# A change to a kernel

A Trainium2 kernel in raw Bass. Each change is traced through the code before it is run; then its result is given, and at the end why.

## The inputs

From the reference program:

~~~python
D_MODEL = 1024
BATCH = 1
SEQ = 256
DEPTH = 1
DEC_BATCH = 8
DEC_SEQ = 1
PAST_LEN = 2048
PAGE_SIZE = 128
GLA_HEADS = 4
GLA_KEY_WIDTH = D_MODEL // 2
GLA_VAL_WIDTH = D_MODEL
GLA_DK = GLA_KEY_WIDTH // GLA_HEADS
GLA_DV = GLA_VAL_WIDTH // GLA_HEADS
GLA_GATE_RANK = 16
GLA_GATE_TAU = 16.0
GLA_CHUNK = 64
RG_WIDTH = D_MODEL
RG_BLOCKS = 8
RG_BLOCK_W = RG_WIDTH // RG_BLOCKS
CONV_W = 4
RG_C = 8.0
N_BRANCH = 2
N_IN = 2 * GLA_KEY_WIDTH + 2 * GLA_VAL_WIDTH + GLA_GATE_RANK + RG_WIDTH + N_BRANCH * D_MODEL
N_EXPERTS = 32
TOP_K = 4
D_EXPERT = D_MODEL
SWIGLU_LIMIT = 7.0
SWIGLU_ALPHA = 1.702
MOE_BLOCK = 128
DEEPNORM_ALPHA = (2.0 * DEPTH) ** 0.25
DEEPNORM_BETA = (8.0 * DEPTH) ** -0.25
LN_EPS = 1e-5
kernel_name = 'gla_rglru_moe_deepnorm_step'
~~~

The reference program's inputs, by name, type and shape:

~~~text
x_prompt: float32 [1, 256, 1024]
x_sample: float32 [8, 1, 1024]
state_gla: float32 [1, 8, 4, 128, 256]
state_rglru: float32 [1, 8, 1024]
state_conv: float32 [1, 8, 3, 1024]
ln1_g: float32 [1, 1024]
ln1_b: float32 [1, 1024]
w_in: float32 [1, 1024, 6160]
gla_w_a2: float32 [1, 16, 512]
gla_b_a: float32 [1, 512]
gla_norm_g: float32 [1, 1024]
rg_conv_w: float32 [1, 4, 1024]
rg_conv_b: float32 [1, 1024]
rg_w_a: float32 [1, 8, 128, 128]
rg_b_a: float32 [1, 1024]
rg_w_x: float32 [1, 8, 128, 128]
rg_b_x: float32 [1, 1024]
rg_lambda: float32 [1, 1024]
b_merge: float32 [1, 2048]
w_branch: float32 [1, 2, 1024, 1024]
w_o: float32 [1, 1024, 1024]
ln2_g: float32 [1, 1024]
ln2_b: float32 [1, 1024]
router_w: float32 [1, 1024, 32]
router_b: float32 [1, 32]
moe_w_gu: float32 [1, 32, 1024, 2048]
moe_b_gu: float32 [1, 32, 2048]
moe_w_down: float32 [1, 32, 1024, 1024]
moe_b_down: float32 [1, 32, 1024]
~~~

## The kernel

This version passes the check below. Parts that the changes do not touch are left out, as marked.

~~~python
from contextlib import ExitStack
import concourse.bass as bass
from concourse import mybir
F32 = mybir.dt.float32
BF16 = mybir.dt.bfloat16
F32R = mybir.dt.float32r
I32 = mybir.dt.int32
ALU = mybir.AluOpType
ACT = mybir.ActivationFunctionType
AX_X = mybir.AxisListType.X
P = 128
D = 1024
NB = D // P
SEQ, DEC = 256, 8
T = SEQ + DEC
H, DK, DV = 4, 128, 256
CH = 64
NCH = SEQ // CH
RANK = 16
CW = 4
CIN = CW - 1 + SEQ + DEC * CW
COUT = CIN - (CW - 1)
E = 32
SPLITS = 3
CAP = 64
PAIRS = E // 2
PASSES = -(-T // CAP)
F = D
ALPHA = 2.0 ** 0.25
EPS = 1e-5
LIMIT, SWISH = 7.0, 1.702
TILES = [(0, P), (P, P), (2 * P, DEC)]
NT = len(TILES)
FAR = 4096.0
WCOL = 256
SLOT = NB * T
PACK = {}
# ... lines 38 to 43 left out
NPACK = _at
OUT_CONVP, OUT_CONVS, OUT_HP, OUT_HS = 0, 24, 24 + 192, 24 + 192 + 8
NOUT = OUT_HS + NB * DEC
# ... lines 47 to 60 left out
def build(nc, xT, w_in, w_branch, w_o, gla_w_a2, rg_w_a, rg_w_x, state_gla, pack, b_gu, ln1_g, ln1_b, ln2_g, ln2_b,
# ... lines 62 to 67 left out
    m0 = xr0 + D
    tiles = []
    def add_tiles(name, matrix, col, blocks):
        for b in range(0, blocks, 2):
            tiles.append((name, b, matrix, col + b * P))
# ... lines 73 to 84 left out
    NSPLIT = len(split_jobs)
    NX = NSPLIT - 3 * NB
    split_of = {n: p for p, n in enumerate(split_jobs)}
    with ExitStack() as ctx:
        def sb(name, shape, dt=F32):
            return ctx.enter_context(nc.sbuf_tensor(name, shape, dt))
        def ps(name, shape):
            return ctx.enter_context(nc.psum_tensor(name, shape, F32))
        def sem(name):
            return ctx.enter_context(nc.semaphore(name))
# ... lines 95 to 101 left out
        WB = NB * P
# ... lines 103 to 109 left out
        def slot(i, first=0, size=SLOT):
            return arena[:, i * SLOT + first:i * SLOT + first + size]
        def blocks(ap, n):
            return ap.rearrange("p (n t) -> p n t", n=n)
        HALF = H * T
# ... lines 115 to 132 left out
        qe = blocks(slot(4, 0, HALF), H)
        ke = blocks(slot(4, HALF, HALF), H)
        gT = blocks(slot(6), NB)
        vtok = slot(0, 0, NT * D).rearrange("p (t n) -> p t n", t=NT)
        kdt = slot(2, 0, NT * H * DK).rearrange("p (t n) -> p t n", t=NT)
        scs = slot(2, NT * H * DK, 8 * CH).rearrange("p (g t) -> p g t", t=CH)
        otok = slot(8, 0, NT * D).rearrange("p (t n) -> p t n", t=NT)
        mgla = blocks(slot(3), NB)
        mrg = blocks(slot(5), NB)
# ... lines 142 to 152 left out
        HF = F // 2
# ... lines 154 to 163 left out
                       slot(2, D + HF, HF).bitcast(BF16)])
        b3 = slot(1, 1024, F).bitcast(BF16)[0:3 * E, :]
        braw = gu_w[0:3 * E, 4, :]
        y2 = slot(0, 0, NT * D).rearrange("p (t n) -> p t n", t=NT)
        consts = sb("consts", [P, NPACK])
        def con(name):
            a, w = PACK[name]
            return consts[:, a:a + w]
        conv_w, conv_b = blocks(con("conv_w"), NB), con("conv_b")
        router_w = blocks(con("router_w"), NB)
        ident = sb("ident", [P, P])
        before = sb("before", [P, P])
        ones = sb("ones", [P, P])
        causal = sb("causal", [P, CH])
        keep = sb("keep", [P, T])
        iota = sb("iota", [P, CAP])
        low_w = sb("low_w", [P, NB, RANK])
        a2 = sb("a2", [RANK, H * DK])
        lowT = sb("lowT", [RANK, T])
        rb = sb("rb", [P, E])
        Sg = sb("Sg", [P, H, DV])
        vdec = vtok[0:64, 2, 0:2 * DV]
        kdec = kdt[0:64, 2, 0:2 * DK]
        odec = otok[:, 2, 0:DV]
        km = slot(9, 1088, 4 * DK)[0:64, :].rearrange("p (a n) -> p a n", a=2)
        dmask = sb("dmask", [64, DEC])
        rest = [ytok[:, 0, :], ytok[:, 1, :], Sg[:, :, :].rearrange("p h v -> p (h v)")]
        ebl = sb("ebl", [P, H, NCH])
        ebd = sb("ebd", [P, H, DEC])
        qd = keep[:, 0:H * DEC * DEC].rearrange("p (h b c) -> p h b c", h=H, b=DEC)
        sp_ = sb("sp_", [P, 5, NB])
        st = sb("st", [P, NT, H, 6])
        mv = sb("mv", [P, NT, H, 2])
        rs = sb("rs", [P, 2, NT * H])
        st1 = sb("st1", [P, NT, 2, 6])
        mv1 = sb("mv1", [P, NT, 2])
        rs1 = sb("rs1", [P, 2, NT])
        outs = sb("outs", [P, NOUT])
        lg = sb("lg", [P, NT, E])
        mx = sb("mx", [P, NT, 8])
        eq = sb("eq", [P, NT, E])
        cum = sb("cum", [P, NT, E])
        cum2 = sb("cum2", [P, NT, E])
        sel = sb("sel", [P, NT, E])
        ex = sb("ex", [P, NT, E])
        red = sb("red", [P, 4, NT])
# ... lines 210 to 214 left out
        NRX = (PASSES + 1) * E
# ... lines 216 to 222 left out
        pool4 = ps("pool4", [P, 4, 512])
        ub = ps("ub", [P, 2, 512])
        ob = ps("ob", [P, 2, 512])
        GATE, UP, DOWN, ACTT = (pool4[:, i, :] for i in range(4))
        GATH, SCAT, SCAT2 = ub, ob, ub
        last_bank = [ub[:, 0, :], ub[:, 1, :], ob[:, 1, :], pool4[:, 2, :], pool4[:, 3, :], ob[:, 0, :]]
        tile_in = [sem(f"tile_in{i}") for i in range(4)]
        filled = [sem(f"filled{i}") for i in range(4)]
        drained = [sem(f"drained{i}") for i in range(4)]
        x_hi, x_lo, w_hi, w_lo_first, w_lo = (sem(n) for n in ("x_hi", "x_lo", "w_hi", "w_lo_first", "w_lo"))
        b_rest = sem("b_rest")
        x_again = sem("x_again")
        x_landed, pack_in, low_in, a2_in, gate_in = (sem(n) for n in ("x_landed", "pack_in", "low_in", "a2_in", "gate_in"))
        ln_in, ln2_in, rb_in, bdn_in = (sem(n) for n in ("ln_in", "ln2_in", "rb_in", "bdn_in"))
        dst_in = [sem(f"dst_in{i}") for i in range(4)]
        dst_out = [sem(f"dst_out{i}") for i in range(4)]
        stored = sem("stored")
        stored_early = sem("stored_early")
        pool_c = sem("pool_c")
        dve = sem("dve_step")
        act = sem("act_step")
        conv_done, rg_exp, rg_root, rg_rooted, rg_done = (sem(n) for n in ("conv_done", "rg_exp", "rg_root", "rg_rooted", "rg_done"))
        z_abs, z_min, z_ln, b_done, b_exp, gla_in = (sem(n) for n in ("z_abs", "z_min", "z_ln", "b_done", "b_exp", "gla_in"))
        gsig = sem("gsig")
        o_full, o_read, u_full, s_done = (sem(n) for n in ("o_full", "o_read", "u_full", "s_done"))
        km_done, d_full, d_done, od_full, od_sb = (sem(n) for n in ("km_done", "d_full", "d_done", "od_full", "od_sb"))
        od_clear = sem("od_clear")
        o_var, o_std, o_norm = (sem(n) for n in ("o_var", "o_std", "o_norm"))
        y_var, y_std, y_norm, x1_done = (sem(n) for n in ("y_var", "y_std", "y_norm", "x1_done"))
        lg_done, ex_done, sel_done, flag_done = (sem(n) for n in ("lg_done", "ex_done", "sel_done", "flag_done"))
        small_done = sem("small_done")
        gu_in = [sem(f"gu_in{k}") for k in range(NB)]
        dn_in = [sem(f"dn_in{k}") for k in range(NB)]
        gu_used, dn_used = sem("gu_used"), sem("dn_used")
        braw_in, b3_step, oh_ready = sem("braw_in"), sem("b3_step"), sem("oh_ready")
        eo_last, xp_hi, xp_mid, xp_lo, xp_r1, xp_r2 = (
            sem(n) for n in ("eo_last", "xp_hi", "xp_mid", "xp_lo", "xp_r1", "xp_r2"))
        eo_zero, x1_small, xp_zero, xp_r1_small = (sem(n) for n in ("eo_zero", "x1_small", "xp_zero", "xp_r1_small"))
        lgt_full, lgt_read = sem("lgt_full"), sem("lgt_read")
        swt_last, last_full, scat_last = (sem(n) for n in ("swt_last", "last_full", "scat_last"))
        act_tr, actt_ready = sem("act_tr"), sem("actt_ready")
        picked, wpicked = sem("picked"), sem("wpicked")
        gath_done, xg_ready = sem("gath_done"), sem("xg_ready")
        gu_read, gclip, sig_done, act_ready = (sem(n) for n in ("gu_read", "gclip", "sig_done", "act_ready"))
        eo_ready, scat_done, scat_read = (sem(n) for n in ("eo_ready", "scat_done", "scat_read"))
        moe_done, fin_full, fin_read, y2_var, y2_std, y2_done, tail = (
            sem(n) for n in ("moe_done", "fin_full", "fin_read", "y2_var", "y2_std", "y2_done", "tail_step"))
        def bank(name):
            return pool4[:, job[name] % 4, :]
        def open_job(eng, name):
            i = job[name]
            if i >= 4:
                eng.wait_ge(drained[i % 4], i // 4)
        def wait_filled(eng, name):
            eng.wait_ge(filled[job[name] % 4], job[name] // 4 + 1)
        def wait_drained(eng, name):
            eng.wait_ge(drained[job[name] % 4], job[name] // 4 + 1)
        fl = lambda name: filled[job[name] % 4]
        dr = lambda name: drained[job[name] % 4]
        def raw_block(p):
            i, half = tile_of[split_jobs[p]]
            return ring[:, i % 4, :, half * P:(half + 1) * P]
        def wait_raw(eng, p):
            i = tile_of[split_jobs[p]][0]
            eng.wait_ge(tile_in[i % 4], 16 * (i // 4 + 1))
        class Steps:
            def __init__(self, eng, s):
                self.eng, self.s, self.n, self.base = eng, s, 0, 0
            def done(self, ins):
                ins.then_inc(self.s, 1)
                self.n += 1
            def settle(self):
                self.eng.wait_ge(self.s, self.base + self.n)
        def moe_loops(eng, body):
            with eng.Fori(0, PAIRS) as pair:
                body(pair, pair)
            eng.wait_ge(flag_done, 1)
            over = eng.value_load(flag[0:1, 0:1], min_val=0, max_val=1)
            with eng.If(over == 1):
                with eng.Fori(1, PASSES) as turn:
                    with eng.Fori(0, PAIRS) as pair:
                        body(turn * PAIRS + pair, pair)
        block = ctx.enter_context(nc.Block())
        @block.sync
        def _(sp):
# ... lines 308 to 329 left out
            for i in range(4):
                sp.wait_ge(dst_out[i], 32)
            def body(it, pair):
                for j in range(2):
                    n = it * 2 + j
                    for k in range(NB):
                        sp.wait_ge(gu_used, n * NB + k + 1)
                        sp.dma_start(gu_w[:, k, :], w_gu[0, bass.ds(pair * 2 + j, 1), k * P:(k + 1) * P, :]
                                     .rearrange("e p n -> (e p) n")).then_inc(gu_in[k], 16)
                    for k in range(NB):
                        sp.wait_ge(dn_used, n * NB + k + 1)
                        sp.dma_start(dn_w[:, k, :], w_down[0, bass.ds(pair * 2 + j, 1), k * P:(k + 1) * P, :]
                                     .rearrange("e p n -> (e p) n")).then_inc(dn_in[k], 16)
# ... lines 343 to 349 left out
        def _(pool):
            g = nc.gpsimd
            g.memset(ident[:, :], 0.0).then_inc(pool_c, 1)
            g.memset(ones[:, :], 1.0).then_inc(pool_c, 1)
            g.memset(keep[:, :], 1.0).then_inc(pool_c, 1)
            g.iota(iota[:, :], pattern=[[1, CAP]], base=0, channel_multiplier=0,
                   allow_small_or_imprecise_dtypes=True).then_inc(pool_c, 1)
            pool.wait_ge(pool_c, 4)
            g.affine_select(out=ident[:, :], in_=ident[:, :], compare_op=ALU.not_equal, fill=1.0, base=0,
# ... lines 359 to 366 left out
            pool.wait_ge(pool_c, 8)
            g.memset(keep[:, 0:SEQ:CH], 0.0).then_inc(pool_c, 1)
            g.memset(keep[:, SEQ:T], 0.0).then_inc(pool_c, 1)
            for part in range(3):
                pool.wait_ge(pool_c, 10 + part)
                g.iota(which[part * E:(part + 1) * E, :], pattern=[[0, CAP]], base=0, channel_multiplier=1,
                       allow_small_or_imprecise_dtypes=True).then_inc(pool_c, 1)
            pool.wait_ge(pool_c, 13)
            g.iota(eid[:, 0:E], pattern=[[1, E]], base=0, channel_multiplier=0,
                   allow_small_or_imprecise_dtypes=True).then_inc(pool_c, 1)
            pool.wait_ge(pool_c, 14)
            g.memset(eid[:, E:E + 1], 0.0).then_inc(pool_c, 1)
            def low_part(p):
                pool.wait_ge(w_hi, p + 1)
                if p > 2:
                    pool.wait_ge(w_lo, p - 2)
                g.tensor_tensor(wl[p % SPLITS][:, :, :], raw_block(p), wh[p % SPLITS][:, :, :], ALU.subtract
                                ).then_inc(w_lo, 1)
# ... lines 385 to 392 left out
            def state_load(b):
                i = b % 4
                pool.wait_ge(dst_out[i], 16)
                pool.dma_start(dstate[i].rearrange("p (h v) -> p h v", h=H),
                               state_gla[0, b].rearrange("h p v -> p h v")).then_inc(dst_in[i], 16)
# ... lines 398 to 413 left out
            low_part(NX + 3)
            pool.wait_ge(s_done, NCH * H)
            pool.dma_start(gla_prompt[0, 0].rearrange("h p v -> p h v"), Sg[:, :, :]).then_inc(stored_early, 16)
            pool.wait_ge(small_done, 4)
            pool.dma_start(small, outs[:, :]).then_inc(stored_early, 16)
# ... lines 419 to 454 left out
        def _(pe):
            mm = nc.tensor.matmul
            def project(name, stage=0):
                p = split_of[name]
                pe.wait_ge(w_hi, p + 1)
                pe.wait_ge(*((w_lo_first, p + 1) if p < 2 else (w_lo, p - 1)))
                open_job(pe, name)
                h, l = wh[p % SPLITS], wl[p % SPLITS]
                for k in range(NB):
                    if name in ("xr0", "b10", "b00", "wo0"):
                        pe.wait_ge(x_lo, stage * NB + k + 1)
                    for w, x in ((h, xh[:, k, :]), (h, xl[k]), (l, xh[:, k, :])):
                        last = mm(bank(name)[:, 0:T], w[:, k, :], x, start=(k == 0 and w is h and x is not xl[k]),
                                  stop=(k == NB - 1 and w is l))
                last.then_inc(fl(name), 1)
            def turn(name, pieces):
                open_job(pe, name)
                for out, in_ in pieces:
                    rows = in_.shape[0]
                    last = nc.tensor.transpose(out, in_, ident[0:rows, 0:rows])
                last.then_inc(fl(name), 1)
            for n in range(NB):
                project(f"xr{n}")
            pe.wait_ge(x_landed, 16)
            open_job(pe, "low")
            pe.wait_ge(low_in, 16)
            for k in range(NB):
                last = mm(bank("low")[0:RANK, 0:T], low_w[:, k, :], x_raw[:, k, :], start=(k == 0), stop=(k == NB - 1))
            last.then_inc(fl("low"), 1)
            for n in range(H):
                project(f"k{n}")
            pe.wait_ge(gate_in, 32)
            for n in range(NB):
                pe.wait_ge(conv_done, n + 1)
                for w, name in enumerate((f"r{n}", f"i{n}")):
                    open_job(pe, name)
                    mm(bank(name)[:, 0:T], gate_w[:, w, n, :], xc[:, n, :], start=True, stop=True).then_inc(fl(name), 1)
            for n in range(H):
                project(f"q{n}")
            for n in range(NB):
                project(f"v{n}")
            wait_drained(pe, "low")
            pe.wait_ge(a2_in, 16)
            for h in range(H):
                open_job(pe, f"z{h}")
                mm(bank(f"z{h}")[:, 0:T], a2[:, h * DK:(h + 1) * DK], lowT[:, :], start=True, stop=True
                   ).then_inc(fl(f"z{h}"), 1)
            for n in range(NB):
                project(f"g{n}")
            pe.wait_ge(pool_c, 10)
            for n in range(NB):
                wait_drained(pe, f"v{n}")
            for t, (first, rows) in enumerate(TILES[:2]):
                for s in range(2):
                    name = f"vt{t}{s}"
                    turn(name, [(bank(name)[0:rows, c * P:(c + 1) * P], vT[:, 4 * s + c, first:first + rows])
                                for c in range(4)])
            def turn_decode(name, pieces):
                open_job(pe, name)
                for j, col, in_ in pieces:
                    last = mm(bank(name)[32 * j:32 * j + DEC, col:col + P], in_, ident[:, :], start=True, stop=True)
                last.then_inc(fl(name), 1)
            turn_decode("vd", [(h % 2, h // 2 * DV + c * P, vT[:, 2 * h + c, SEQ:T])
                               for h in (0, 2, 1, 3) for c in range(2)])
            pe.wait_ge(gla_in, 4)
            for t, (first, rows) in enumerate(TILES[:2]):
                name = f"kt{t}"
                turn(name, [(bank(name)[0:rows, h * DK:(h + 1) * DK], kd[:, h, first:first + rows]) for h in range(H)])
            turn_decode("kd", [(h % 2, h // 2 * DK, kd[:, h, SEQ:T]) for h in (0, 2, 1, 3)])
            open_job(pe, "sc")
            for c in range(NCH):
                p0, cols = (c % 2) * CH, slice(c * CH, (c + 1) * CH)
                for h in range(H):
                    g = 2 * h + c // 2
                    last = mm(bank("sc")[p0:p0 + CH, g * CH:(g + 1) * CH], ke[:, h, cols], qe[:, h, cols],
                              start=True, stop=True)
            last.then_inc(fl("sc"), 1)
            def chunk(c):
                t, p0, cols = c // 2, (c % 2) * CH, slice(c * CH, (c + 1) * CH)
                rows = slice(p0, p0 + CH)
                if c == 2:
                    pe.wait_ge(o_read, 1)
                for h in range(H):
                    out = ob[rows, h // 2, (h % 2) * DV:(h % 2 + 1) * DV]
                    if c:
                        pe.wait_ge(s_done, (c - 1) * H + h + 1)
                    last = mm(out, scs[rows, 2 * h + t, :], vtok[rows, t, h * DV:(h + 1) * DV],
                              start=True, stop=(c == 0))
                    if c:
                        last = mm(out, qe[:, h, cols], Sg[:, h, :], start=False, stop=True)
                last.then_inc(o_full, 1)
                for h in range(H):
                    if c and h % 2 == 0:
                        pe.wait_ge(s_done, (c - 1) * H + h + 2)
                    last = mm(ub[:, h // 2, (h % 2) * DV:(h % 2 + 1) * DV], kdt[rows, t, h * DK:(h + 1) * DK],
                              vtok[rows, t, h * DV:(h + 1) * DV], start=True, stop=True)
                    if h % 2:
                        last.then_inc(u_full, 1)
            for name in [f"vt{t}{s}" for t in range(2) for s in range(2)] + ["vd", "kt0", "kt1", "kd", "sc"]:
                wait_drained(pe, name)
            for c in range(NCH):
                chunk(c)
                project(f"m{2 * c}")
                project(f"m{2 * c + 1}")
            pe.wait_ge(o_read, 2)
            for b in range(DEC):
                pe.wait_ge(km_done, b + 1)
                pe.wait_ge(s_done, NCH * H)
                if b:
                    pe.wait_ge(d_done, b)
                for h in range(H):
                    j, c = h % 2, h // 2
                    last = mm(ub[:, j, c * DV:(c + 1) * DV], km[32 * j:32 * j + DEC, b % 2, c * DK:(c + 1) * DK],
                              vdec[32 * j:32 * j + DEC, c * DV:(c + 1) * DV], start=True, stop=True)
                last.then_inc(d_full, 1)
                project(f"m{NB + b}")
                pe.wait_ge(d_done, b + 1)
                for h in range(H):
                    last = mm(ob[32 * h:32 * h + DEC, 0, 0:DV], qd[:, h, b, :],
                              dstate[b % 4][:, h * DV:(h + 1) * DV], start=(b == 0), stop=True,
                              skip_group_check=True)
                last.then_inc(od_full, 1)
            pe.wait_ge(rg_done, 2)
            for n in range(NB):
                project(f"b1{n}", 1)
            pe.wait_ge(o_norm, NT)
            for n in range(NB):
                name = f"ot{n}"
                h, c = n // 2, n % 2
                open_job(pe, name)
                for t, (first, rows) in enumerate(TILES[:2]):
                    nc.tensor.transpose(bank(name)[:, first:first + rows], otok[0:rows, t, n * P:(n + 1) * P], ident[:, :])
                own = slice(32 * h, 32 * h + DEC)
                nc.tensor.transpose(bank(name)[:, SEQ:T], odec[own, c * P:(c + 1) * P], ident[own, own]
                                    ).then_inc(fl(name), 1)
            for n in range(NB):
                project(f"b0{n}", 2)
            for s in range(2):
                for n in (range(6), range(6, NB))[s]:
                    project(f"wo{n}", 3)
                if s == 1:
                    wait_filled(pe, "wo7")
                    pe.wait_ge(od_full, DEC)
                    pe.sem_inc(gu_used, NB)
                    pe.sem_inc(dn_used, NB)
                for n in range(4 * s, 4 * s + 4):
                    wait_drained(pe, f"wo{n}")
                for t, (first, rows) in enumerate(TILES):
                    name = f"yt{t}{s}"
                    turn(name, [(bank(name)[0:rows, c * P:(c + 1) * P], yT[:, 4 * s + c, first:first + rows])
                                for c in range(4)])
            pe.wait_ge(y_norm, NT)
            def logits(k):
                wait_drained(pe, f"xt{k}")
                return mm(ob[0:E, 0, 0:T], router_w[:, k, :], x1T[:, k, :], start=(k == 0), stop=(k == NB - 1))
            for n in range(NB):
                name = f"xt{n}"
# ... lines 612 to 623 left out
            for t in range(NT):
                for s in range(t + 1):
                    mm(bank("rk")[:, t * E:(t + 1) * E], (before16 if s == t else ones16)[:, :], sel16[:, s, :],
                       start=(s == 0), stop=(s == t))
            for s in range(NT):
                last = mm(bank("rk")[:, NT * E:(NT + 1) * E], ones16[:, :], sel16[:, s, :], start=(s == 0), stop=(s == NT - 1))
            last.then_inc(fl("rk"), 1)
            def gather():
                for n in range(NB):
                    for t in range(NT):
                        for part in range(3):
                            last = mm(GATH[:, n // 4, n % 4 * P:(n % 4 + 1) * P], xparts[t][part][:, n * P:(n + 1) * P],
                                      pick[:, t, :], start=(t == 0 and part == 0), stop=(t == NT - 1 and part == 2))
                last.then_inc(gath_done, 1)
            def turn_weights(done):
                for t, (first, rows) in enumerate(TILES):
                    last = nc.tensor.transpose(SCAT[:, 0, first:first + rows], wpick[0:rows, t, :],
                                               ident[0:rows, 0:rows])
                last.then_inc(done, 1)
# ... lines 643 to 646 left out
            pe.wait_ge(bdn_in, 16)
            def body(it, pair):
                for j in range(2):
                    n = it * 2 + j
# ... lines 651 to 706 left out
            for u in range(2 * NT):
                first, rows = TILES[u // 2]
                mm(last_bank[u][0:rows, :], swT[:, first:first + rows], eo[:, u % 2 * 512:(u % 2 + 1) * 512],
                   start=True, stop=True).then_inc(last_full, 1)
        @block.scalar
        def _(sc):
            me = Steps(sc, act)
            a = nc.scalar.activation
            def high_part(p):
                if p >= NSPLIT:
                    return
                if p >= SPLITS:
                    wait_filled(sc, split_jobs[p - SPLITS])
                wait_raw(sc, p)
                nc.scalar.copy(wh[p % SPLITS][:, :, :], raw_block(p)).then_inc(w_hi, 1)
            def after(name):
                high_part(split_of[name] + SPLITS)
            def high_operand(k, src):
                nc.scalar.copy(xh[:, k, :], src[:, k, :]).then_inc(x_hi, 1)
            sc.wait_ge(x_landed, 16)
            for k in range(NB):
# ... lines 728 to 736 left out
            for n in range(NB):
                wait_filled(sc, f"xr{n}")
                nc.scalar.copy(cin[:, n, CW - 1:CW - 1 + SEQ], bank(f"xr{n}")[:, 0:SEQ])
                nc.scalar.copy(cin[:, n, 2 * (CW - 1) + SEQ:CIN:CW], bank(f"xr{n}")[:, SEQ:T]).then_inc(dr(f"xr{n}"), 1)
                after(f"xr{n}")
            wait_filled(sc, "low")
            nc.scalar.copy(lowT[:, :], bank("low")[0:RANK, 0:T]).then_inc(dr("low"), 1)
            for h in range(H):
                wait_filled(sc, f"k{h}")
                nc.scalar.copy(kT[:, h, :], bank(f"k{h}")[:, 0:T]).then_inc(dr(f"k{h}"), 1)
                after(f"k{h}")
            for n in range(NB):
# ... lines 749 to 751 left out
            for h in range(H):
                wait_filled(sc, f"q{h}")
                nc.scalar.mul(qT[:, h, :], bank(f"q{h}")[:, 0:T], DK ** -0.5).then_inc(dr(f"q{h}"), 1)
                after(f"q{h}")
            sc.wait_ge(z_min, 1)
# ... lines 757 to 765 left out
            for n in range(4):
                wait_filled(sc, f"v{n}")
                nc.scalar.copy(vT[:, n, :], bank(f"v{n}")[:, 0:T]).then_inc(dr(f"v{n}"), 1)
                if n >= 2:
                    after(f"v{n}")
            sc.wait_ge(rg_root, 1)
            a(root, root, ACT.Sqrt).then_inc(rg_rooted, 1)
            for n in range(4, NB):
                wait_filled(sc, f"v{n}")
                nc.scalar.copy(vT[:, n, :], bank(f"v{n}")[:, 0:T]).then_inc(dr(f"v{n}"), 1)
                after(f"v{n}")
            sc.wait_ge(rg_done, 2)
# ... lines 778 to 791 left out
            for n in range(NB):
                wait_filled(sc, f"g{n}")
                a(gT[:, n, :], bank(f"g{n}")[:, 0:T], ACT.Sigmoid).then_inc(gsig, 1)
                if n >= 2:
                    after(f"g{n}")
            for t, (first, rows) in enumerate(TILES[:2]):
                for s in range(2):
                    name = f"vt{t}{s}"
                    wait_filled(sc, name)
                    nc.scalar.copy(vtok[0:rows, t, s * 512:(s + 1) * 512], bank(name)[0:rows, :]).then_inc(dr(name), 1)
            wait_filled(sc, "vd")
            nc.scalar.copy(vdec[0:DEC, :], bank("vd")[0:DEC, :])
            nc.scalar.copy(vdec[32:32 + DEC, :], bank("vd")[32:32 + DEC, :]).then_inc(dr("vd"), 1)
            def merge_gate(n):
                wait_filled(sc, f"m{n}")
                dst = mgla[:, n, :] if n < NB else mrg[:, n - NB, :]
                a(dst, bank(f"m{n}")[:, 0:T], ACT.Sigmoid, bias=con("b_merge")[:, n:n + 1]).then_inc(dr(f"m{n}"), 1)
                after(f"m{n}")
            sc.wait_ge(gla_in, 5)
            for name in ("kt0", "kt1", "kd"):
                wait_filled(sc, name)
            for c in range(NCH):
                if c % 2 == 1:
                    sc.wait_ge(o_full, c + 1)
                    nc.scalar.copy(otok[:, c // 2, :], ob[:, :, :].rearrange("p a n -> p (a n)")).then_inc(o_read, 1)
                merge_gate(2 * c)
                merge_gate(2 * c + 1)
            sc.wait_ge(braw_in, 48)
            for b in range(DEC):
                merge_gate(NB + b)
                if b < 3:
                    sc.wait_ge(*((pool_c, 15), (b_rest, 1), (b_rest, 2))[b])
                    r = slice(0, (3 - b) * E)
                    nc.scalar.copy(b3[r, :], braw[r, :]).then_inc(b3_step, 1)
            wait_filled(sc, f"m{2 * NB - 1}")
            for k in range(NB):
                high_operand(k, hs)
            sc.wait_ge(od_full, DEC)
            sc.wait_ge(od_clear, 1)
            for h in range(H):
                own = slice(32 * h, 32 * h + DEC)
                last = nc.scalar.copy(odec[own, :], ob[own, 0, 0:DV])
            last.then_inc(od_sb, 1)
            sc.wait_ge(o_var, 1)
            a(rs[:, 0, 0:2 * H], rs[:, 0, 0:2 * H], ACT.Sqrt).then_inc(o_std, 1)
            for n in range(3):
                after(f"b1{n}")
            sc.wait_ge(o_var, 2)
# ... lines 840 to 852 left out
            for s in range(2):
                for t, (first, rows) in enumerate(TILES):
                    name = f"yt{t}{s}"
                    wait_filled(sc, name)
                    nc.scalar.copy(ytok[0:rows, t, s * 512:(s + 1) * 512], bank(name)[0:rows, :]).then_inc(dr(name), 1)
            sc.wait_ge(y_var, 1)
            a(rs1[:, 0, :], rs1[:, 0, :], ACT.Sqrt).then_inc(y_std, 1)
            def x1_hi(t):
                rows = TILES[t][1]
                if t == 2:
                    sc.wait_ge(x1_small, 2)
                    sc.wait_ge(xp_zero, 3)
                else:
                    sc.wait_ge(x1_done, t + 1)
                nc.scalar.copy(xparts[t][0][0:rows, :], x1[0:rows, t, :]).then_inc(xp_hi, 1)
            def x1_mid(t):
                rows = TILES[t][1]
                if t == 2:
                    sc.wait_ge(xp_r1_small, 1)
                else:
                    sc.wait_ge(xp_r1, t + 1)
                nc.scalar.copy(xparts[t][1][0:rows, :], rest[t][0:rows, :]).then_inc(xp_mid, 1)
            for n in range(NB):
                wait_filled(sc, f"xt{n}")
# ... lines 877 to 882 left out
            sc.wait_ge(lgt_full, 1)
            nc.scalar.copy(lgT, ob[0:E, 0, 0:T]).then_inc(lgt_read, 1)
            x1_mid(1)
            for i, t in enumerate((2, 0, 1)):
                rows = TILES[t][1]
                sc.wait_ge(xp_r2, i + 1)
                nc.scalar.copy(xparts[t][2][0:rows, :], rest[t][0:rows, :]).then_inc(xp_lo, 1)
            sc.wait_ge(lg_done, 1)
            a(ex[:, :, :], ex[:, :, :], ACT.Exp).then_inc(ex_done, 1)
            sc.wait_ge(gath_done, 1)
            nc.scalar.copy(xg, GATH[:, :, :].rearrange("p a n -> p (a n)").rearrange("p (n c) -> p n c", n=NB)
                           ).then_inc(xg_ready, 1)
            nc.scalar.copy(rs[0:1, 0, 0:1], ident[0:1, 0:1]).then_inc(eo_ready, 1)
            def body(it, pair):
                for j in range(2):
                    n = it * 2 + j
                    sc.wait_ge(gclip, n + 1)
                    a(sbuf_, gbuf, ACT.Sigmoid, scale=SWISH).then_inc(sig_done, 1)
                    sc.wait_ge(act_tr, n + 1)
                    nc.scalar.copy(act_t, ACTT.rearrange("p (c s) -> p c s", c=4)).then_inc(actt_ready, 1)
                    if j == 1:
                        sc.wait_ge(gath_done, it + 2)
# ... lines 905 to 912 left out
            moe_loops(sc, body)
            nc.scalar.copy(rs[0:1, 0, 1:2], ident[0:1, 0:1]).then_inc(eo_last, 1)
            for t, (first, rows) in enumerate(TILES):
                sc.wait_ge(y2_var, t + 1)
                a(rs1[0:rows, 0, t:t + 1], rs1[0:rows, 0, t:t + 1], ACT.Sqrt).then_inc(y2_std, 1)
        @block.vector
        def _(v):
            me = Steps(v, dve)
            V = nc.vector
            stt, tt, ts = V.scalar_tensor_tensor, V.tensor_tensor, V.tensor_scalar
            def low_operand(k, src, stage):
                v.wait_ge(x_hi, stage * NB + k + 1)
                tt(xl[k], src[:, k, :], xh[:, k, :], ALU.subtract).then_inc(x_lo, 1)
# ... lines 926 to 969 left out
            v.wait_ge(rg_exp, 2 * NB)
            stt(root, root, 1.0, rgate, ALU.add, ALU.mult).then_inc(rg_root, 1)
            for n in range(NB):
                wait_drained(v, f"i{n}")
# ... lines 974 to 1004 left out
            me.settle()
            bcc = bc[:, :, 0:SEQ].rearrange("p h (c t) -> p h c t", c=NCH)
            V.tensor_copy(ebl[:, :, :], bcc[:, :, :, CH - 1]).then_inc(b_done, 1)
            v.wait_ge(b_done, 1)
            tt(zb[:, :, 0:SEQ].rearrange("p h (c t) -> p h c t", c=NCH), bcc,
               ebl[:, :, :].unsqueeze(3).to_broadcast([P, H, NCH, CH]), ALU.subtract).then_inc(b_done, 1)
            v.wait_ge(b_exp, 2)
            tt(qe, qT, eb, ALU.mult).then_inc(gla_in, 1)
            tt(ke, kT, enb, ALU.mult).then_inc(gla_in, 1)
            v.wait_ge(b_exp, 3)
            tt(kd[:, :, 0:SEQ], kT[:, :, 0:SEQ], zb[:, :, 0:SEQ], ALU.mult).then_inc(gla_in, 1)
            V.tensor_copy(kd[:, :, SEQ:T], kT[:, :, SEQ:T]).then_inc(gla_in, 1)
            v.wait_ge(b_done, 2)
            me.done(V.tensor_copy(ebl[:, :, :], eb[:, :, CH - 1:SEQ:CH]))
            me.done(V.memset(qd, 0.0))
            me.settle()
# ... lines 1021 to 1023 left out
            for n in range(NB):
                v.wait_ge(gsig, n + 1)
                stt(gT[:, n, :], bank(f"g{n}")[:, 0:T], con("norm_g")[:, n:n + 1], gT[:, n, :], ALU.mult, ALU.mult
                    ).then_inc(dr(f"g{n}"), 1)
            for t, (first, rows) in enumerate(TILES[:2]):
                name = f"kt{t}"
                wait_filled(v, name)
                V.tensor_copy(kdt[0:rows, t, :], bank(name)[0:rows, :]).then_inc(dr(name), 1)
            me.done(V.memset(kdec, 0.0))
            me.done(V.memset(dmask[:, :], 0.0))
            wait_filled(v, "kd")
            me.settle()
            for j in range(2):
                own = slice(32 * j, 32 * j + DEC)
                me.done(V.tensor_copy(dmask[own, :], ident[own, own]))
                last = V.tensor_copy(kdec[own, :], bank("kd")[own, 0:2 * DK])
            last.then_inc(dr("kd"), 1)
            wait_filled(v, "sc")
            tt(scs, bank("sc").rearrange("p (g t) -> p g t", t=CH),
               causal[:, :].unsqueeze(1).to_broadcast([P, 8, CH]), ALU.mult).then_inc(dr("sc"), 1)
            wait_drained(v, "kd")
            me.settle()
            def k_row(b):
                ts(km[:, b % 2, :], kdec, dmask[:, b:b + 1], None, ALU.mult).then_inc(km_done, 1)
            k_row(0)
            k_row(1)
            me.settle()
            v.wait_ge(gla_in, 5)
            for c in range(NCH):
                for h in range(H):
                    if h % 2 == 0:
                        v.wait_ge(u_full, c * 2 + h // 2 + 1)
                    if h == 0:
                        v.wait_ge(o_full, c + 1)
                        if c:
                            v.wait_ge(s_done, c * H)
                    u = ub[:, h // 2, (h % 2) * DV:(h % 2 + 1) * DV]
                    if c:
                        stt(Sg[:, h, :], Sg[:, h, :], ebl[:, h, c:c + 1], u, ALU.mult, ALU.add).then_inc(s_done, 1)
                    else:
                        V.tensor_copy(Sg[:, h, :], u).then_inc(s_done, 1)
            def norm_stats(tiles_):
                for t in tiles_:
                    rows = TILES[t][1]
                    for h in range(H):
                        me.done(V.bn_stats(st[0:rows, t, h, :], otok[0:rows, t, h * DV:(h + 1) * DV]))
                me.settle()
                for t in tiles_:
                    rows = TILES[t][1]
                    for h in range(H):
                        me.done(V.bn_aggr(mv[0:rows, t, h, :], st[0:rows, t, h, :]))
                me.settle()
                a, b, rows = tiles_[0], tiles_[-1] + 1, TILES[tiles_[0]][1]
                ts(rs[0:rows, 0, a * H:b * H].rearrange("p (t h) -> p t h", h=H), mv[0:rows, a:b, :, 1], EPS, None, ALU.add
                   ).then_inc(o_var, 1)
            V.memset(odec, 0.0).then_inc(od_clear, 1)
            for b in range(DEC):
                v.wait_ge(dst_in[b % 4], 16 * (b // 4 + 1))
                v.wait_ge(d_full, b + 1)
                for h in range(H):
                    sl = dstate[b % 4][:, h * DV:(h + 1) * DV]
                    last = stt(sl, sl, ebd[:, h, b:b + 1], ub[:, h % 2, h // 2 * DV:(h // 2 + 1) * DV], ALU.mult, ALU.add)
                last.then_inc(d_done, 1)
                if b in (1, 2):
                    v.wait_ge(b3_step, b)
                    r = slice(0, (3 - b) * E)
                    tt(braw[r, :], braw[r, :], b3[r, :], ALU.subtract).then_inc(b_rest, 1)
                if b + 2 < DEC:
                    k_row(b + 2)
            for k in range(NB):
                low_operand(k, hs, 1)
            v.wait_ge(o_read, 2)
            norm_stats([0, 1])
            def normalise(t):
                rows = TILES[t][1]
                for h in range(H):
                    o = otok[0:rows, t, h * DV:(h + 1) * DV]
                    last = ts(o, o, mv[0:rows, t, h, 0:1], rs[0:rows, 1, t * H + h:t * H + h + 1], ALU.subtract, ALU.mult)
                last.then_inc(o_norm, 1)
            def norm_stats_decode():
                me.done(V.bn_stats(st[:, 2, 0, :], odec))
                me.settle()
                me.done(V.bn_aggr(mv[:, 2, 0, :], st[:, 2, 0, :]))
                me.settle()
                ts(rs[:, 0, 2 * H:2 * H + 1], mv[:, 2, 0, 1:2], EPS, None, ALU.add).then_inc(o_var, 1)
# ... lines 1109 to 1145 left out
            for n in range(NB):
                wait_filled(v, f"wo{n}")
                stt(yT[:, n, :], x_res[:, n, :], ALPHA, bank(f"wo{n}")[:, 0:T], ALU.mult, ALU.add).then_inc(dr(f"wo{n}"), 1)
                if n in (1, 3):
                    V.memset(xparts[2][n // 2], 0.0).then_inc(xp_zero, 1)
# ... lines 1151 to 1221 left out
            def choose(first):
                tt(pick.rearrange("p t (j c) -> p t j c", j=2), iota4,
                   rankx[:, :, first].unsqueeze(3).to_broadcast([P, NT, 2, CAP]), ALU.is_equal).then_inc(picked, 1)
# ... lines 1225 to 1229 left out
            def one_hot(first):
                ts(oh[:, :], which[:, :], eid[:, first], None, ALU.is_equal).then_inc(oh_ready, 1)
# ... lines 1232 to 1250 left out
            ts(flag[:, :], red[:, 0, 0:1], float(CAP), None, ALU.is_gt).then_inc(flag_done, 1)
            def body(it, pair):
                me.n, me.base = 0, it * STEP + base
                for j in range(2):
# ... lines 1255 to 1282 left out
            STEP = 2
# ... lines 1284 to 1303 left out
            def finish(t):
                rows = TILES[t][1]
                y = y2[0:rows, t, :]
                me.done(stt(y, y, mv1[0:rows, t, 0:1], ln2[0:rows, 0, :], ALU.subtract, ALU.mult))
                v.wait_ge(y2_std, t + 1)
                me.done(V.reciprocal(rs1[0:rows, 1, t:t + 1], rs1[0:rows, 0, t:t + 1]))
                me.settle()
                stt(y, y, rs1[0:rows, 1, t:t + 1], ln2[0:rows, 1, :], ALU.mult, ALU.add).then_inc(y2_done, 1)
            v.wait_ge(fin_read, 2 * NT)
            for t, (first, rows) in enumerate(TILES):
# ... lines 1314 to 1326 left out
_NAMES = ("xT", "w_in", "w_branch", "w_o", "gla_w_a2", "rg_w_a", "rg_w_x", "state_gla", "pack", "moe_b_gu", "ln1_g", "ln1_b",
          "ln2_g", "ln2_b", "router_b", "moe_w_gu", "moe_w_down", "moe_b_down")
_OUTS = (("y_prompt", (1, SEQ, D)), ("y_sample", (DEC, 1, D)), ("gla_prompt", (1, 1, H, DK, DV)),
         ("gla_sample", (1, DEC, H, DK, DV)), ("small", (P, NOUT)))
def kernel(**inputs):
# ... lines 1332 to 1335 left out
    def channels(a):
        a = np.moveaxis(a, -1, 0)
        a = a.reshape((-1, P) + a.shape[1:])
        return np.moveaxis(a, 1, 0)
# ... lines 1340 to 1353 left out
    for name in _NAMES:
        a = np.ascontiguousarray(x[name])
        arrays[f"in_{name}"] = a
        args.append(nc.dram_tensor(f"in_{name}", a.shape, mybir.dt.from_np(a.dtype), kind="ExternalInput").ap())
    for name, shape in _OUTS:
        args.append(nc.dram_tensor(f"out_{name}", shape, F32, kind="ExternalOutput").ap())
# ... lines 1360 to 1362 left out
    def rows(a, inner):
        a = a.reshape((P, NB) + inner)
        return np.moveaxis(a, (1, 0), (-2, -1)).reshape(inner + (D,))
# ... lines 1366 to 1372 left out
~~~

## The check

Each version is built for the chip and then run in the instruction-level simulator with its race detector on. The run must end, and the outputs must be finite and agree with the reference within bounds. A version can fail by a data race, a semaphore race, a deadlock, NaN or inf, wrong values, a read of memory that it has not written, or a refusal by the build. The simulator fills memory that was never written with NaN and refuses most reads of bytes that still belong to an earlier tile. The race detector takes semaphore waits and drains, with what follows from them, as order. Queue order serves between TensorE's matmuls and transposes, except in the row-tile case below; on another engine it does not order a compute instruction's write after an earlier compute instruction's read, whatever the distance. It also counts as data races, when nothing orders them, two engines on one PSUM bank and 32-partition quadrant, reads included; two matmuls from different row tiles of one tiling mode into one bank and quadrant; and two Pool instructions in which different Q7 cores both read or both write the same 16 partitions, the cores being counted from each operand's start partition. A wait on an engine's compute instruction covers its earlier compute instructions. Most reads of SBUF or PSUM bytes last written under another tensor's name are refused, padding included.

## Change 1, to the kernel above

~~~diff
--- before.py
+++ after.py
@@ -182,10 +182,11 @@
         lowT = sb("lowT", [RANK, T])
         rb = sb("rb", [P, E])
         Sg = sb("Sg", [P, H, DV])
+        Se = slot(9, 256, H * DV).rearrange("p (h v) -> p h v", h=H)
         vdec = vtok[0:64, 2, 0:2 * DV]
         kdec = kdt[0:64, 2, 0:2 * DK]
         odec = otok[:, 2, 0:DV]
-        km = slot(9, 1088, 4 * DK)[0:64, :].rearrange("p (a n) -> p a n", a=2)
+        km = slot(9, 1280, 4 * DK)[0:64, :].rearrange("p (a n) -> p a n", a=2)
         dmask = sb("dmask", [64, DEC])
         rest = [ytok[:, 0, :], ytok[:, 1, :], Sg[:, :, :].rearrange("p h v -> p (h v)")]
         ebl = sb("ebl", [P, H, NCH])
@@ -244,7 +245,7 @@
         conv_done, rg_exp, rg_root, rg_rooted, rg_done = (sem(n) for n in ("conv_done", "rg_exp", "rg_root", "rg_rooted", "rg_done"))
         z_abs, z_min, z_ln, b_done, b_exp, gla_in = (sem(n) for n in ("z_abs", "z_min", "z_ln", "b_done", "b_exp", "gla_in"))
         gsig = sem("gsig")
-        o_full, o_read, u_full, s_done = (sem(n) for n in ("o_full", "o_read", "u_full", "s_done"))
+        o_full, o_read, u_full, s_done, sg_read = (sem(n) for n in ("o_full", "o_read", "u_full", "s_done", "sg_read"))
         km_done, d_full, d_done, od_full, od_sb = (sem(n) for n in ("km_done", "d_full", "d_done", "od_full", "od_sb"))
         od_clear = sem("od_clear")
         o_var, o_std, o_norm = (sem(n) for n in ("o_var", "o_std", "o_norm"))
@@ -522,40 +523,60 @@
                 turn(name, [(bank(name)[0:rows, h * DK:(h + 1) * DK], kd[:, h, first:first + rows]) for h in range(H)])
             turn_decode("kd", [(h % 2, h // 2 * DK, kd[:, h, SEQ:T]) for h in (0, 2, 1, 3)])
             open_job(pe, "sc")
-            for c in range(NCH):
-                p0, cols = (c % 2) * CH, slice(c * CH, (c + 1) * CH)
-                for h in range(H):
-                    g = 2 * h + c // 2
+            for g in range(2 * H):
+                h, t = g // 2, g % 2
+                for p0 in (0, CH):
+                    cols = slice(t * P + p0, t * P + p0 + CH)
                     last = mm(bank("sc")[p0:p0 + CH, g * CH:(g + 1) * CH], ke[:, h, cols], qe[:, h, cols],
                               start=True, stop=True)
             last.then_inc(fl("sc"), 1)
-            def chunk(c):
-                t, p0, cols = c // 2, (c % 2) * CH, slice(c * CH, (c + 1) * CH)
-                rows = slice(p0, p0 + CH)
-                if c == 2:
-                    pe.wait_ge(o_read, 1)
-                for h in range(H):
-                    out = ob[rows, h // 2, (h % 2) * DV:(h % 2 + 1) * DV]
-                    if c:
-                        pe.wait_ge(s_done, (c - 1) * H + h + 1)
-                    last = mm(out, scs[rows, 2 * h + t, :], vtok[rows, t, h * DV:(h + 1) * DV],
-                              start=True, stop=(c == 0))
-                    if c:
-                        last = mm(out, qe[:, h, cols], Sg[:, h, :], start=False, stop=True)
-                last.then_inc(o_full, 1)
-                for h in range(H):
-                    if c and h % 2 == 0:
-                        pe.wait_ge(s_done, (c - 1) * H + h + 2)
-                    last = mm(ub[:, h // 2, (h % 2) * DV:(h % 2 + 1) * DV], kdt[rows, t, h * DK:(h + 1) * DK],
-                              vtok[rows, t, h * DV:(h + 1) * DV], start=True, stop=True)
-                    if h % 2:
-                        last.then_inc(u_full, 1)
+            def place(h, p0):
+                q0_ = p0 if h < 2 else CH - p0
+                return ob[q0_:q0_ + CH, h // 2, (h % 2) * DV:(h % 2 + 1) * DV]
+            def intra(t):
+                for h in range(2):
+                    for p0 in (0, CH):
+                        for head in (h, h + 2):
+                            rows = slice(p0, p0 + CH)
+                            mm(place(head, p0), scs[rows, 2 * head + t, :], vtok[rows, t, head * DV:(head + 1) * DV],
+                               start=True, stop=True, skip_group_check=True)
+            def inter(c, state):
+                cols = slice(c * CH, (c + 1) * CH)
+                for h in range(2):
+                    for head in (h, h + 2):
+                        last = mm(place(head, c % 2 * CH), qe[:, head, cols], state[:, head, :], start=False, stop=True,
+                                  skip_group_check=True)
+                return last
+            def update(t, pair):
+                for h in (2 * pair, 2 * pair + 1):
+                    for i in range(2):
+                        rows = slice(i * CH, (i + 1) * CH)
+                        last = mm(ub[:, i, (h % 2) * DV:(h % 2 + 1) * DV], kdt[rows, t, h * DK:(h + 1) * DK],
+                                  vtok[rows, t, h * DV:(h + 1) * DV], start=True, stop=True)
+                last.then_inc(u_full, 1)
             for name in [f"vt{t}{s}" for t in range(2) for s in range(2)] + ["vd", "kt0", "kt1", "kd", "sc"]:
                 wait_drained(pe, name)
-            for c in range(NCH):
-                chunk(c)
-                project(f"m{2 * c}")
-                project(f"m{2 * c + 1}")
+            intra(0)
+            update(0, 0)
+            project("m0")
+            pe.wait_ge(s_done, 4)
+            update(0, 1)
+            project("m1")
+            pe.wait_ge(s_done, 8)
+            inter(1, Se).then_inc(o_full, 1)
+            project("m2")
+            pe.wait_ge(o_read, 1)
+            intra(1)
+            update(1, 0)
+            inter(2, Sg).then_inc(sg_read, 1)
+            project("m3")
+            pe.wait_ge(s_done, 12)
+            update(1, 1)
+            project("m4")
+            pe.wait_ge(s_done, 14)
+            inter(3, Se).then_inc(o_full, 1)
+            for n in range(5, NB):
+                project(f"m{n}")
             pe.wait_ge(o_read, 2)
             for b in range(DEC):
                 pe.wait_ge(km_done, b + 1)
@@ -583,7 +604,14 @@
                 h, c = n // 2, n % 2
                 open_job(pe, name)
                 for t, (first, rows) in enumerate(TILES[:2]):
-                    nc.tensor.transpose(bank(name)[:, first:first + rows], otok[0:rows, t, n * P:(n + 1) * P], ident[:, :])
+                    if h < 2:
+                        nc.tensor.transpose(bank(name)[:, first:first + rows], otok[0:rows, t, n * P:(n + 1) * P],
+                                            ident[:, :])
+                        continue
+                    for p0 in (0, CH):
+                        swap = slice(CH - p0, P - p0)
+                        nc.tensor.transpose(bank(name)[:, first + p0:first + p0 + CH], otok[swap, t, n * P:(n + 1) * P],
+                                            ident[swap, swap])
                 own = slice(32 * h, 32 * h + DEC)
                 nc.tensor.transpose(bank(name)[:, SEQ:T], odec[own, c * P:(c + 1) * P], ident[own, own]
                                     ).then_inc(fl(name), 1)
@@ -810,12 +838,11 @@
             sc.wait_ge(gla_in, 5)
             for name in ("kt0", "kt1", "kd"):
                 wait_filled(sc, name)
-            for c in range(NCH):
-                if c % 2 == 1:
-                    sc.wait_ge(o_full, c + 1)
-                    nc.scalar.copy(otok[:, c // 2, :], ob[:, :, :].rearrange("p a n -> p (a n)")).then_inc(o_read, 1)
-                merge_gate(2 * c)
-                merge_gate(2 * c + 1)
+            for n in range(NB):
+                if n in (2, 5):
+                    sc.wait_ge(o_full, n // 2)
+                    nc.scalar.copy(otok[:, n // 5, :], ob[:, :, :].rearrange("p a n -> p (a n)")).then_inc(o_read, 1)
+                merge_gate(n)
             sc.wait_ge(braw_in, 48)
             for b in range(DEC):
                 merge_gate(NB + b)
@@ -1049,19 +1076,23 @@
             k_row(1)
             me.settle()
             v.wait_ge(gla_in, 5)
-            for c in range(NCH):
-                for h in range(H):
-                    if h % 2 == 0:
-                        v.wait_ge(u_full, c * 2 + h // 2 + 1)
-                    if h == 0:
-                        v.wait_ge(o_full, c + 1)
-                        if c:
-                            v.wait_ge(s_done, c * H)
-                    u = ub[:, h // 2, (h % 2) * DV:(h % 2 + 1) * DV]
-                    if c:
-                        stt(Sg[:, h, :], Sg[:, h, :], ebl[:, h, c:c + 1], u, ALU.mult, ALU.add).then_inc(s_done, 1)
-                    else:
-                        V.tensor_copy(Sg[:, h, :], u).then_inc(s_done, 1)
+            for t in range(2):
+                for pair in range(2):
+                    at = 8 * t + 4 * pair
+                    v.wait_ge(u_full, 2 * t + pair + 1)
+                    for h in (2 * pair, 2 * pair + 1):
+                        u = ub[:, 0, (h % 2) * DV:(h % 2 + 1) * DV]
+                        if t:
+                            stt(Se[:, h, :], Sg[:, h, :], ebl[:, h, 2:3], u, ALU.mult, ALU.add).then_inc(s_done, 1)
+                        else:
+                            V.tensor_copy(Se[:, h, :], u).then_inc(s_done, 1)
+                    v.wait_ge(s_done, at + 2)
+                    if t:
+                        v.wait_ge(sg_read, 1)
+                    for h in (2 * pair, 2 * pair + 1):
+                        u = ub[:, 1, (h % 2) * DV:(h % 2 + 1) * DV]
+                        c = 2 * t + 1
+                        stt(Sg[:, h, :], Se[:, h, :], ebl[:, h, c:c + 1], u, ALU.mult, ALU.add).then_inc(s_done, 1)
             def norm_stats(tiles_):
                 for t in tiles_:
                     rows = TILES[t][1]
~~~

### Trace

1. The hunks in order.
- `Se` is new: arena slot 9, columns 256..1279. `km` moves from slot 9 column 1088 to 1280.
- A new semaphore, `sg_read`.
- PE: the `sc` loop is reordered. `chunk` becomes `intra`, `inter` and `update`, touching `ob` and `ub` (two banks each), `u_full`, `o_full`, `sg_read`, and waits on `s_done` and `o_read`.
- PE: the `ot{n}` transposes for heads 2 and 3 split into two 64-row pieces with swapped halves.
- ACT: the copies of `ob` into `otok` move to n = 2 and n = 5.
- DVE: the state recurrence now alternates `Se` and `Sg`, on `s_done`.

2. Space and names. SLOT = 8·264 = 2112 columns. `Se` takes 256..1279 and `km` takes 1280..1791. They are disjoint and inside the slot, and no tensor is added. Both are views of the arena, so the tensor name does not change. Other users of slot 9 are in omitted lines and are not judged.

3. The `sc` reorder. For g = 0..7, h = g//2 and t = g%2, and p0 in {0, 64} gives columns t·128 + p0. The old g = 2h + c//2 gives the same pairs. Every matmul has K=128, start and stop both true, with no later accumulation. The values are the same.

4. Recurrence. At t=0, `Se` = u0 and `Sg` = Se·ebl[1] + u1. At t=1, `Se` = Sg·ebl[2] + u0 and `Sg` = Se·ebl[3] + u1. `update` sends row half i to `ub[:, i, ...]`, so bank 0 is the even chunk and bank 1 the odd one, matching the `u` reads. The arithmetic is right.

5. Counts of `s_done`. t=0 pair 0: Se 1,2 and Sg 3,4. t=0 pair 1: Se 5,6 and Sg 7,8. t=1 pair 0: Se 9,10 and Sg 11,12. t=1 pair 1: Se 13,14 and Sg 15,16. DVE waits `at + 2` = 2, 6, 10, 14 before reading Se.
- PE waits 4 before `update(0, 1)` reuses the same `ub` columns, and 8 before `inter(1, Se)`.
- It waits 12 before `update(1, 1)`, and 14 before `inter(3, Se)`.
- The end value of 16 still meets `NCH * H`.

6. Does DVE overwrite Se while `inter(1, Se)` reads it? The t=1 write follows `wait_ge(u_full, 3)`, set by `update(1, 0)` behind `inter(1)` in PE order; a wait covers earlier instructions. Sg at t=1 follows `v.wait_ge(sg_read, 1)`, set by `inter(2, Sg)`. DVE's t=1 read of Sg follows u_full 3, which PE issues after s_done 8. These are ordered.

7. Could it deadlock? ACT at n=2 waits o_full 1, set by PE after m0, m1 and s_done 8. PE's m3 and m4 need weight parts prepared after gates m0 and m1, which ACT processes before n=2 stops it. At n=5 ACT waits o_full 2, set after m4; gate m4 precedes it. PE's `o_read` 1 wait sits after m2 is issued. DVE's u_full waits of 1..4 each have an `update`. No cycle shows in the printed lines.

8. Row tiles in `intra`. With p0=0 the contraction uses rows 0..63, with p0=64 rows 64..127. `place` puts heads 0,1 in bank 0 at rows p0, and heads 2,3 in bank 1 at rows 64−p0. So bank 0 low quadrants see only row tile 0 and its high ones only row tile 64; bank 1 is the reverse. `inter` has K=128, another tiling mode. `update` keeps row tile 0 in `ub` bank 0 and row tile 64 in bank 1. No clash here.

9. Do the written bits survive between `intra` and `inter`? Order in bank 0, low quadrants, of `intra(0)`: head 0, columns 0..255, start=True; later head 1, columns 256..511, start=True. The high quadrants go the same way, head 0 then head 1. Bank 1 has head 2 then head 3. The Trainium skill's PSUM page states that a first-flag matmul clears bits over the whole 2 KiB bank on the quadrants it writes. So head 1's start clears head 0's bits, and head 3's clears head 2's.
- `inter(1, Se)` then writes head 0, rows 64..127, with start=False onto clear bits: it overwrites the partial sum. Head 2 does likewise; heads 1 and 3 add properly.
- The old code ran each head's two matmuls back to back, so the next start came after that sum was complete. `skip_group_check=True` only silences a check.
- `inter(2, Sg)` and `inter(3, Se)` repeat this after `intra(1)`. Chunks 1, 2 and 3 of heads 0 and 2 lose their intra-chunk term: finite, wrong values.

10. The `ot{n}` transposes, heads 2 and 3 (n = 4..7). For p0=0, `swap` = 64..127; for p0=64, `swap` = 0..63. This undoes `place` correctly: token half 0 of head 2 lies in rows 64..127. `ident[swap, swap]` is an identity block with matching start partitions. The values are in order.

11. Which row tiles and which bank do those transposes use? Input `otok[swap, t, n * P:(n + 1) * P]` has K=64 and M=128: tiling of 64 rows by 128 columns. Output is `bank(name)[:, first + p0:first + p0 + CH]`, all 128 partitions, hence all four quadrants of one bank. For n=4:
- t=0 p0=0: row tile 64, columns 0..63.
- t=0 p0=64: row tile 0, columns 64..127.
- t=1 p0=0: row tile 64, columns 128..191.
- t=1 p0=64: row tile 0, columns 192..255.

Is there a wait between them? `open_job(pe, name)` stands before the loop, and the only increment is on the final decode transpose. Nothing separates the first from the second. The tensor-engine and PSUM pages of the Trainium skill say that different row tiles run concurrently and may not write one bank at the same time; software must keep them apart. Disjoint columns do not help, since the bank and quadrant are shared. Queue order is excluded across row tiles by the check. The old form used `otok[0:rows, ...]` with 128 rows, one row tile only, so this conflict is new.

12. The decode transpose of `odec[own, ...]` has K=8 at partition 32h, a different mode from the 64-row pieces, so that pair adds nothing.

13. Remaining reads. ACT reads `ob` after o_full, and PE rewrites it after `o_read` 1 and 2. `norm_stats` waits o_read 2, and the per-row statistics commute with the half swap of heads 2 and 3, each row staying one token of that head.

14. Weighing. Two faults are certain: the unordered row-tile pair in `ot4`..`ot7` (step 11), and the lost partial sums (step 9). The sums go wrong earlier in the program but stay finite, and show only when outputs are compared at the end. The row-tile pair is a bank conflict that the race detector meets during the run. The forecast is a data race, with wrong values behind it.

Verdict before the run: it fails with a data race (chance of passing: 3 in 100).

### Result

The version failed with a data race.

~~~text
PsumBankConflict: PSUM bank conflict (core 0): PE WRITE(pool4) and the earlier PE WRITE(pool4) both use PSUM bank 2, partitions 0-31, and nothing orders them: the earlier instruction is PE instruction #1545 and engine PE is only synchronized with PE instructions through #1535. PSUM collision: two Tensor Engine matmuls from different row tiles (stationary operands at SBUF partitions 64 and 0, tiling mode 64x128) write the same PSUM bank quadrant (partitions 0-127 and 0-127) without ordering. The PE array runs different row tiles of one tiling mode concurrently; on trn2 this is NRT error 1004 (PSUM_COLLISION) at 4 or more fp32 columns per matmul and silently wrong sums at 1-2 columns.
Prior Instruction I-2801 :  PE Matmult wait:S[drained2]>=22 out=[dt.float32@pool4_set+1024:[[2048, 128], [1, 64]]] in=[dt.float32@ident_set+8256:[[128, 64], [1, 64]], dt.float32@arena_set+1369088:[[21120, 64], [1, 128]]] start_tensor_calc=True stop_tensor_calc=True is_transpose=True tile_size=(64, 128) tile_position=(64, 0) 
Current Instruction I-2802 :  PE Matmult out=[dt.float32@pool4_set+1088:[[2048, 128], [1, 64]]] in=[dt.float32@ident_set:[[128, 64], [1, 64]], dt.float32@arena_set+17408:[[21120, 64], [1, 128]]] start_tensor_calc=True stop_tensor_calc=True is_transpose=True tile_size=(64, 128) tile_position=(0, 0) 
~~~

## Trying a fix

Step 11 found it: I-2801 and I-2802 are n=4, t=0, row tiles 64 then 0, both writing `pool4` bank 2. Both halves need one full-height row tile. Step 9's lost `ob` partial sums need the first flag only on the opening write per bank and quadrant.

~~~diff
--- before.py
+++ after.py
@@ -540,5 +540,5 @@
                             rows = slice(p0, p0 + CH)
                             mm(place(head, p0), scs[rows, 2 * head + t, :], vtok[rows, t, head * DV:(head + 1) * DV],
-                               start=True, stop=True, skip_group_check=True)
+                               start=(h == 0), stop=True, skip_group_check=True)
             def inter(c, state):
                 cols = slice(c * CH, (c + 1) * CH)
@@ -611,6 +611,6 @@
                     for p0 in (0, CH):
                         swap = slice(CH - p0, P - p0)
-                        nc.tensor.transpose(bank(name)[:, first + p0:first + p0 + CH], otok[swap, t, n * P:(n + 1) * P],
-                                            ident[swap, swap])
+                        mm(bank(name)[:, first + p0:first + p0 + CH], otok[0:rows, t, n * P:(n + 1) * P],
+                           ident[:, swap], start=True, stop=True)
                 own = slice(32 * h, 32 * h + DEC)
                 nc.tensor.transpose(bank(name)[:, SEQ:T], odec[own, c * P:(c + 1) * P], ident[own, own]
~~~

With K=128 both swapped halves use one row tile, so queue order serves; `ident[:, swap]` selects the same tokens, as `turn_decode` already does with a plain matmul. Heads 0 and 2 clear each bank's quadrants; heads 1 and 3 overwrite clear bits, and `inter` then adds to all four. Semaphore counts stay the same. The remaining risk is a later user of arena slot 9 in left-out lines, or a build rule on the mixed writes. Chance of passing: 88 in 100.

The patched version passed the check.

The run confirms that the pair in `ot4` to `ot7` is ordered and that the outputs agree in the simulator; the patched version was not run on a chip. The patch cures both faults. It gives up the two half-height row tiles of those turns, and so any overlap between them, but keeps `place` and the rest of the change. Neither hunk was tested alone.

## Why change 1 failed

The deciding rule is in the message and on the PSUM page of the Trainium skill: two row tiles of one tiling mode may not write one bank and quadrant unordered, and disjoint columns do not help. Before the change, each of these transposes took all 128 rows of `otok`, so one row tile wrote the bank and queue order served.

For the second fault the same page gives the rule: a first-flag matmul clears the written bits of the whole bank on its quadrants, and a later matmul without the flag overwrites where the bit is clear. The old `chunk` was safe because it finished each head's sum before the next head's start.

A chip would be harmed by the row-tile pair: the page gives error 1004 at four or more fp32 columns, and each piece here writes 64.

The trace in hindsight. Step 11 decided the case: it named the pair that the run reported. Step 9's second fault agrees with the code and the PSUM page, but the failing run stopped before the outputs were compared, so its wrong values were not shown. The patched version has neither fault: with `start=(h == 0)`, heads 1 and 3 overwrite on cleared bits and leave the bits of heads 0 and 2 set. Its pass also settles, for the simulator, the doubts on deadlock, slot 9 and recurrence order, since those lines stayed; steps 2 and 7 rested partly on left-out lines.

To carry over. When a TensorE transpose or matmul is split along its contraction rows, check that pieces on different row tiles of one tiling mode write different banks or quadrants, or have a wait or an explicit drain between them. When groups sharing a bank and quadrant are interleaved, check which `start=True` clears another group's bits before its accumulation ends.
